# Differential-attention steps scheduled one projection slot earlier in each second-block layer, with the residual updates moved to match

A Trainium2 kernel in raw Bass, reviewed for correctness before it was run.

## The reference

~~~python
import math
import jax, jax.numpy as jnp
from jax import lax
import numpy as np
D_MODEL = 1024
BATCH = 1
SEQ = 512
DEPTH = 2
N_HEADS = 16
N_KV_HEADS = 4
HEAD_DIM = 64
GROUP = N_HEADS // N_KV_HEADS
ATTN_WIDTH = N_HEADS * HEAD_DIM
KV_WIDTH = N_KV_HEADS * HEAD_DIM
WINDOW = 128
BLOCK = 128
ATTN_IN = 2 * ATTN_WIDTH + 2 * KV_WIDTH
POOL_WIDTH = D_MODEL
POOL_WINDOWS = (2, 4, 8, 16)
N_POOL_GROUPS = len(POOL_WINDOWS)
POOL_GC = POOL_WIDTH // N_POOL_GROUPS
POOL_IN = 2 * POOL_WIDTH
N_MIXERS = 2
N_A = (DEPTH + 1) // 2
N_B = DEPTH // 2
EPS = 1e-6
def rmsnorm(x, g):
    xf = x.astype(jnp.float32)
    y = xf * lax.rsqrt(jnp.mean(xf * xf, axis=-1, keepdims=True) + EPS)
    return (y * g.astype(jnp.float32)).astype(x.dtype)
def swa_with_sinks(q, k, v, sinks):
    B, S = q.shape[0], q.shape[1]
    nb = S // BLOCK
    qb = q.reshape(B, nb, BLOCK, N_KV_HEADS, GROUP, HEAD_DIM)
    def band(t):
        tb = t.reshape(B, nb, BLOCK, N_KV_HEADS, HEAD_DIM)
        prev = jnp.pad(tb, ((0, 0), (1, 0), (0, 0), (0, 0), (0, 0)))[:, :-1]
        return jnp.concatenate([prev, tb], axis=2)
    kc, vc = band(k), band(v)
    s = jnp.einsum('bnqhgd,bnkhd->bnhgqk', qb, kc).astype(jnp.float32)
    s = s * (1.0 / math.sqrt(HEAD_DIM))
    qi = jnp.arange(BLOCK)[:, None]
    kj = jnp.arange(2 * BLOCK)[None, :]
    diff = qi + BLOCK - kj
    in_band = (diff >= 0) & (diff < WINDOW)
    not_pad = (jnp.arange(nb)[:, None, None] > 0) | (kj[None] >= BLOCK)
    valid = in_band[None] & not_pad
    s = jnp.where(valid[None, :, None, None], s, -jnp.inf)
    sink = sinks.astype(jnp.float32).reshape(N_KV_HEADS, GROUP)[:, :, None, None]
    m = jnp.maximum(jnp.max(s, axis=-1, keepdims=True), sink)
    p = jnp.exp(s - m)
    denom = jnp.sum(p, axis=-1, keepdims=True) + jnp.exp(sink - m)
    p = (p / denom).astype(v.dtype)
    o = jnp.einsum('bnhgqk,bnkhd->bnqhgd', p, vc)
    return o.reshape(B, S, ATTN_WIDTH)
def attn_layer(h, w_in, sinks, w_out):
    B, S, _ = h.shape
    proj = h @ w_in
    q, k, v, z = jnp.split(proj, [ATTN_WIDTH, ATTN_WIDTH + KV_WIDTH, ATTN_WIDTH + 2 * KV_WIDTH], axis=-1)
    q = q.reshape(B, S, N_KV_HEADS, GROUP, HEAD_DIM)
    k = k.reshape(B, S, N_KV_HEADS, HEAD_DIM)
    v = v.reshape(B, S, N_KV_HEADS, HEAD_DIM)
    o = swa_with_sinks(q, k, v, sinks)
    return (o * jax.nn.silu(z)) @ w_out
def multiscale_pool(u):
    B, S, _ = u.shape
    uf = u.astype(jnp.float32).reshape(B, S, N_POOL_GROUPS, POOL_GC)
    cs = jnp.pad(jnp.cumsum(uf, axis=1), ((0, 0), (1, 0), (0, 0), (0, 0)))
    outs = []
    for gi, w in enumerate(POOL_WINDOWS):
        c = cs[:, :, gi]
        lower = jnp.pad(c[:, :S + 1 - w], ((0, 0), (w - 1, 0), (0, 0)))
        count = jnp.minimum(jnp.arange(1, S + 1), w).astype(jnp.float32)[None, :, None]
        outs.append((c[:, 1:] - lower) / count - uf[:, :, gi])
    return jnp.stack(outs, axis=2).astype(u.dtype)
def pool_layer(h, w_in, w_mix, scale, w_out):
    B, S, _ = h.shape
    u, z = jnp.split(h @ w_in, [POOL_WIDTH], axis=-1)
    p = multiscale_pool(u)
    m = jnp.einsum('bsgc,gcd->bsgd', p, w_mix).reshape(B, S, POOL_WIDTH) * scale
    return (m * jax.nn.silu(z)) @ w_out
def first_inputs(seed: int = 0) -> dict:
    key = jax.random.key(seed)
    ks = jax.random.split(key, 12)
    out_scale = 1.0 / math.sqrt(2.0 * DEPTH)
    x = jax.random.normal(ks[0], (BATCH, SEQ, D_MODEL), jnp.float32)
    norm_g = 1.0 + 0.05 * jax.random.normal(ks[1], (DEPTH, D_MODEL), jnp.float32)
    attn_w_in = jax.random.normal(ks[2], (N_A, D_MODEL, ATTN_IN), jnp.float32) * D_MODEL ** -0.5
    attn_sinks = 0.5 * jax.random.normal(ks[3], (N_A, N_HEADS), jnp.float32)
    attn_w_out = jax.random.normal(ks[4], (N_A, ATTN_WIDTH, D_MODEL), jnp.float32) * ATTN_WIDTH ** -0.5 * out_scale
    pool_w_in = jax.random.normal(ks[5], (N_B, D_MODEL, POOL_IN), jnp.float32) * D_MODEL ** -0.5
    pool_w_mix = jax.random.normal(ks[6], (N_B, N_POOL_GROUPS, POOL_GC, POOL_GC), jnp.float32) * POOL_GC ** -0.5
    pool_scale = 1.0 + 0.1 * jax.random.normal(ks[7], (N_B, POOL_WIDTH), jnp.float32)
    pool_w_out = jax.random.normal(ks[8], (N_B, POOL_WIDTH, D_MODEL), jnp.float32) * POOL_WIDTH ** -0.5 * out_scale
    final_g = 1.0 + 0.05 * jax.random.normal(ks[9], (D_MODEL,), jnp.float32)
    return {"x": x, "norm_g": norm_g, "attn_w_in": attn_w_in, "attn_sinks": attn_sinks,
            "attn_w_out": attn_w_out, "pool_w_in": pool_w_in, "pool_w_mix": pool_w_mix,
            "pool_scale": pool_scale, "pool_w_out": pool_w_out, "final_g": final_g}
def first_block(x, norm_g, attn_w_in, attn_sinks, attn_w_out, pool_w_in, pool_w_mix,
              pool_scale, pool_w_out, final_g):
    for i in range(DEPTH):
        h = rmsnorm(x, norm_g[i])
        j = i // N_MIXERS
        if i % N_MIXERS == 0:
            y = attn_layer(h, attn_w_in[j], attn_sinks[j], attn_w_out[j])
        else:
            y = pool_layer(h, pool_w_in[j], pool_w_mix[j], pool_scale[j], pool_w_out[j])
        x = x + y.astype(x.dtype)
    return rmsnorm(x, final_g)
CHUNK = 64
Q_BLOCK = 128
ROPE_THETA = 10000.0
SB_HEAD_DIM = 64
SB_WIDTH = D_MODEL // 2
SB_HEADS = SB_WIDTH // SB_HEAD_DIM
DF_HEAD_DIM = 64
DF_WIDTH = D_MODEL - SB_WIDTH
DF_HEADS = DF_WIDTH // (2 * DF_HEAD_DIM)
MIX_WIDTH = SB_WIDTH + DF_WIDTH
PROJ_WIDTH = 3 * SB_WIDTH + 3 * DF_WIDTH
D_FF = 4 * D_MODEL
def rmsnorm_2(x, g):
    xf = x.astype(jnp.float32)
    y = xf * lax.rsqrt(jnp.mean(xf * xf, axis=-1, keepdims=True) + EPS) * g.astype(jnp.float32)
    return y.astype(x.dtype)
def rope(x, pos):
    d = x.shape[-1]
    inv = 1.0 / (ROPE_THETA ** (jnp.arange(0, d, 2, dtype=jnp.float32) / d))
    ang = pos.astype(jnp.float32)[:, None] * inv[None, :]
    ang = jnp.concatenate([ang, ang], axis=-1)
    shape = (1, x.shape[1]) + (1,) * (x.ndim - 3) + (d,)
    cos = jnp.cos(ang).reshape(shape)
    sin = jnp.sin(ang).reshape(shape)
    xf = x.astype(jnp.float32)
    x1, x2 = xf[..., : d // 2], xf[..., d // 2:]
    rot = jnp.concatenate([-x2, x1], axis=-1)
    return (xf * cos + rot * sin).astype(x.dtype)
def stick_breaking_attention(q, k, v):
    B, S, H, d = q.shape
    nb = S // Q_BLOCK
    scale = d ** -0.5
    kh = k.transpose(0, 2, 1, 3)
    vh = v.transpose(0, 2, 1, 3)
    qb = q.transpose(0, 2, 1, 3).reshape(B, H, nb, Q_BLOCK, d).transpose(2, 0, 1, 3, 4)
    kpos = jnp.arange(S)
    qpos = kpos.reshape(nb, Q_BLOCK)
    def block(args):
        qblk, qp = args
        z = jnp.einsum('bhqd,bhkd->bhqk', qblk, kh).astype(jnp.float32) * scale
        strict = kpos[None, :] < qp[:, None]
        log_beta = jax.nn.log_sigmoid(z)
        log_keep = jnp.where(strict, jax.nn.log_sigmoid(-z), 0.0)
        between = lax.cumsum(log_keep, axis=log_keep.ndim - 1, reverse=True) - log_keep
        w = jnp.where(strict, jnp.exp(log_beta + between), 0.0)
        return jnp.einsum('bhqk,bhkd->bhqd', w.astype(vh.dtype), vh)
    out = lax.map(block, (qb, qpos))
    return out.transpose(1, 0, 3, 2, 4).reshape(B, S, H * d)
def differential_attention(q, k, v, lam):
    B, S, H, _, d = q.shape
    dv = v.shape[-1]
    nb = S // Q_BLOCK
    scale = d ** -0.5
    kh = k.transpose(0, 2, 3, 1, 4)
    vh = v.transpose(0, 2, 1, 3)
    qb = q.transpose(0, 2, 3, 1, 4).reshape(B, H, 2, nb, Q_BLOCK, d).transpose(3, 0, 1, 2, 4, 5)
    kchunk = jnp.arange(S) // CHUNK
    qpos = jnp.arange(S).reshape(nb, Q_BLOCK)
    neg = jnp.finfo(jnp.float32).min
    def block(args):
        qblk, qp = args
        s = jnp.einsum('bhmqd,bhmkd->bhmqk', qblk, kh).astype(jnp.float32) * scale
        allowed = kchunk[None, :] <= (qp // CHUNK)[:, None]
        p = jax.nn.softmax(jnp.where(allowed, s, neg), axis=-1)
        attn = p[:, :, 0] - lam * p[:, :, 1]
        return jnp.einsum('bhqk,bhkd->bhqd', attn.astype(vh.dtype), vh)
    out = lax.map(block, (qb, qpos))
    return out.transpose(1, 0, 3, 2, 4).reshape(B, S, H, dv)
def second_inputs(seed: int = 0) -> dict:
    key = jax.random.key(seed)
    ks = jax.random.split(key, 14)
    f32 = jnp.float32
    out_scale = (2.0 * DEPTH) ** -0.5
    x = jax.random.normal(ks[0], (BATCH, SEQ, D_MODEL), f32)
    w_in = jax.random.normal(ks[1], (DEPTH, D_MODEL, PROJ_WIDTH), f32) * D_MODEL ** -0.5
    w_o = jax.random.normal(ks[2], (DEPTH, MIX_WIDTH, D_MODEL), f32) * (MIX_WIDTH ** -0.5) * out_scale
    attn_norm = 1.0 + 0.02 * jax.random.normal(ks[3], (DEPTH, D_MODEL), f32)
    subln_norm = 1.0 + 0.02 * jax.random.normal(ks[4], (DEPTH, 2 * DF_HEAD_DIM), f32)
    lam_q1 = 0.1 * jax.random.normal(ks[5], (DEPTH, DF_HEAD_DIM), f32)
    lam_k1 = 0.1 * jax.random.normal(ks[6], (DEPTH, DF_HEAD_DIM), f32)
    lam_q2 = 0.1 * jax.random.normal(ks[7], (DEPTH, DF_HEAD_DIM), f32)
    lam_k2 = 0.1 * jax.random.normal(ks[8], (DEPTH, DF_HEAD_DIM), f32)
    mlp_norm = 1.0 + 0.02 * jax.random.normal(ks[9], (DEPTH, D_MODEL), f32)
    w_ff1 = jax.random.normal(ks[10], (DEPTH, D_MODEL, D_FF), f32) * D_MODEL ** -0.5
    w_ff2 = jax.random.normal(ks[11], (DEPTH, D_FF, D_MODEL), f32) * (D_FF ** -0.5) * out_scale
    final_norm = 1.0 + 0.02 * jax.random.normal(ks[12], (D_MODEL,), f32)
    return {"x": x, "w_in": w_in, "w_o": w_o, "attn_norm": attn_norm,
            "subln_norm": subln_norm, "lam_q1": lam_q1, "lam_k1": lam_k1,
            "lam_q2": lam_q2, "lam_k2": lam_k2, "mlp_norm": mlp_norm,
            "w_ff1": w_ff1, "w_ff2": w_ff2, "final_norm": final_norm}
def second_block(x, w_in, w_o, attn_norm, subln_norm, lam_q1, lam_k1, lam_q2, lam_k2,
              mlp_norm, w_ff1, w_ff2, final_norm):
    B, S, _ = x.shape
    pos = jnp.arange(S)
    splits = np.cumsum([SB_WIDTH, SB_WIDTH, SB_WIDTH, DF_WIDTH, DF_WIDTH]).tolist()
    for l in range(DEPTH):
        h = rmsnorm_2(x, attn_norm[l])
        proj = jnp.einsum('bsd,de->bse', h, w_in[l])
        sb_q, sb_k, sb_v, df_q, df_k, df_v = jnp.split(proj, splits, axis=-1)
        sb_out = stick_breaking_attention(
            sb_q.reshape(B, S, SB_HEADS, SB_HEAD_DIM),
            sb_k.reshape(B, S, SB_HEADS, SB_HEAD_DIM),
            sb_v.reshape(B, S, SB_HEADS, SB_HEAD_DIM))
        lambda_init = 0.8 - 0.6 * math.exp(-0.3 * l)
        lam = (jnp.exp(jnp.sum(lam_q1[l].astype(jnp.float32) * lam_k1[l].astype(jnp.float32)))
               - jnp.exp(jnp.sum(lam_q2[l].astype(jnp.float32) * lam_k2[l].astype(jnp.float32)))
               + lambda_init)
        dq = rope(df_q.reshape(B, S, DF_HEADS, 2, DF_HEAD_DIM), pos)
        dk = rope(df_k.reshape(B, S, DF_HEADS, 2, DF_HEAD_DIM), pos)
        dvv = df_v.reshape(B, S, DF_HEADS, 2 * DF_HEAD_DIM)
        df_heads = differential_attention(dq, dk, dvv, lam)
        df_out = (rmsnorm_2(df_heads, subln_norm[l]) * (1.0 - lambda_init)).reshape(B, S, DF_WIDTH)
        mixed = jnp.concatenate([sb_out, df_out.astype(sb_out.dtype)], axis=-1)
        x = x + jnp.einsum('bse,ed->bsd', mixed, w_o[l])
        h = rmsnorm_2(x, mlp_norm[l])
        u = jnp.square(jax.nn.relu(jnp.einsum('bsd,df->bsf', h, w_ff1[l])))
        x = x + jnp.einsum('bsf,fd->bsd', u, w_ff2[l])
    return rmsnorm_2(x, final_norm)
def setup_inputs(seed=0):
    out = dict(first_inputs(seed))
    for name, value in second_inputs(seed + 1).items():
        if name != "x":
            out[name + "_2"] = value
    return out
def reference(
    x, norm_g, attn_w_in, attn_sinks, attn_w_out, pool_w_in, pool_w_mix, pool_scale, pool_w_out,
    final_g, w_in_2, w_o_2, attn_norm_2, subln_norm_2, lam_q1_2, lam_k1_2, lam_q2_2, lam_k2_2,
    mlp_norm_2, w_ff1_2, w_ff2_2, final_norm_2,
):
    x = first_block(
        x, norm_g, attn_w_in, attn_sinks, attn_w_out, pool_w_in, pool_w_mix, pool_scale,
        pool_w_out, final_g,
    )
    return second_block(
        x, w_in_2, w_o_2, attn_norm_2, subln_norm_2, lam_q1_2, lam_k1_2, lam_q2_2, lam_k2_2,
        mlp_norm_2, w_ff1_2, w_ff2_2, final_norm_2,
    )
_drawn_inputs = setup_inputs
def setup_inputs(seed=0):
    import zlib
    import numpy as np
    out = dict(_drawn_inputs(seed))
    spreads = {}
    factors = {'attn_sinks': 8.0,
     'attn_norm_2': 4.056,
     'subln_norm_2': 7.766,
     'lam_q2_2': 8.0,
     'mlp_norm_2': 3.682,
     'final_norm_2': 2.845}
    for name, (base, spread) in spreads.items():
        noise = np.random.default_rng([zlib.crc32(name.encode()), seed]).standard_normal(out[name].shape)
        drawn = base * np.exp(spread * noise) if base else spread * noise
        out[name] = __import__('jax').numpy.asarray(drawn.astype(out[name].dtype))
    for name, factor in factors.items():
        out[name] = (out[name] * factor).astype(out[name].dtype)
    return out
~~~

## The kernel before

This version passed the check below.

Parts that the change does not touch are left out, as marked.

~~~python
import math
from contextlib import ExitStack
import concourse.bass as bass
from concourse import mybir
F32 = mybir.dt.float32
F32R = mybir.dt.float32r
BF16 = mybir.dt.bfloat16
ALU = mybir.AluOpType
ACT = mybir.ActivationFunctionType
P = 128
EPS = 1e-6
NEG = -1e30
class Tally:
    def __init__(self):
        self.n = {}
    def take(self, name, k=1):
        before = self.n.get(name, 0)
        self.n[name] = before + k
        return before
def make_plan(depth):
    tally = Tally()
    def slot(kind, j, results, **more):
        return dict(kind=kind, j=j, t=tally.take("t"), r=tally.take("r", results), n=results, steps=[], **more)
    def use_in_place(step):
        k = step["op"]
        if k in ("swa_qk", "df_qk", "sb_qk", "stat"):
            step["zd"] = tally.take("z_done")
            step["z"] = tally.n.get("z", 0)
            if k != "sb_qk" or step["last"]:
                tally.take("z")
        if k in ("swa_t", "df_t", "sb_t", "df_f"):
            step["p0"] = tally.take("p0", 4 if k == "swa_t" else 1)
        if k in ("swa_pv", "df_pv") or k == "sb_pv" and step["i"] == 0:
            step["o"] = tally.take("o")
        elif k in ("sb_pv", "sb_o", "df_sq"):
            step["o"] = step["of"]["o"]
        return step
    def use(**step):
        return use_in_place(step)
    plan = {}
    tally.take("r", 8)
    attn = [slot("k", j, 1) for j in range(2)] + [slot("v", j, 2) for j in range(2)]
    attn += [slot("q", j, 1) for j in range(8)] + [slot("z", j, 1) for j in range(8)]
    attn += [slot("out", j, 1) for j in range(8)]
    plan["attn"] = attn
    for s in attn:
        s["operand"] = "M" if s["kind"] == "out" else "X"
    attn[4]["steps"].append(use(op="stat", columns=True))
    for i in range(10):
        for op, pair in (("swa_pv", i - 2), ("swa_qk", i), ("swa_t", i - 1)):
            if 0 <= pair < 8:
                attn[6 + i]["steps"].append(use(op=op, pair=pair))
    pool = [slot("pu", j, 1) for j in range(8)] + [slot("pz", j, 1) for j in range(8)]
    pool += [slot("mix", j, 4) for j in range(2)] + [slot("out", j, 1) for j in range(8)]
    plan["pool"] = pool
    for s in pool:
        s["operand"] = "M" if s["kind"] == "mix" else "X"
    pool[0]["steps"].append(use(op="stat"))
    for l in range(depth):
        s = []
        for name in ("df", "df", "sb", "sb"):
            half = len(s) // 6 % 2
            s += [slot(name + "k", 2 * half + j, 1) for j in range(2)]
            s += [slot(name + "q", 2 * half + j, 1) for j in range(2)]
            s += [slot(name + "v", 2 * half + j, 2) for j in range(2)]
        s += [slot("wo", j, 2, second=j >= 4) for j in range(8)]
        plan["layer", l] = s
        for x in s:
            x["operand"] = "X" if x["kind"] == "wo" else "M"
        s[0]["steps"].append(use(op="stat", columns=True, mid=l == 0))
        if l == 0:
            s[1]["steps"].append(use(op="stat", res=True))
        todo = []
        def at(position, **step):
            todo.append((position, step))
            return step
        for d in range(4):
            first = 4 * (5 + 3 * d)
            for i, when in enumerate((0, 2, 2)):
                at(first + when, op="df_qk", d=d, i=i)
            for i in range(3):
                at(first + 10 + i, op="df_t", d=d, i=i)
            out_ = at(first + 14, op="df_pv", d=d)
            at(first + 14, op="df_sq", d=d, of=out_)
            at(first + 18, op="df_f", d=d)
        for p in range(4):
            first = 4 * (18 + 2 * p)
            for i, when in enumerate((0, 2, 5)):
                at(first + when, op="sb_qk", p=p, i=i, last=p == 3 and i == 2)
            for i in range(5):
                at(first + 6 + i, op="sb_t", p=p, i=i)
            out_ = at(first + 11, op="sb_pv", p=p, i=0)
            at(first + 12, op="sb_o", p=p, of=out_)
        order = ["df_f", "df_t", "sb_t", "df_qk", "sb_qk", "df_pv", "sb_pv", "df_sq", "sb_o"]
        for position, step in sorted(todo, key=lambda x: (x[0], order.index(x[1]["op"]))):
            step["part"] = position % 4
            s[position // 4]["steps"].append(use_in_place(step))
        plan["ff_stat", l] = use(op="stat")
        plan["ff", l] = (tally.take("t", 64), tally.take("r", 64))
        plan["ff_free", l] = tuple(tally.n[k] for k in ("z", "p0", "o"))
    plan["last_stat"] = use(op="stat", columns=True)
    plan["o"] = tally.n["o"]
    plan["tiles"] = tally.n["t"]
    return plan
def build(nc, x, norm_g, attn_w_in, attn_sinks, attn_w_out, pool_w_in, pool_w_mix, pool_scale,
          pool_w_out, final_g, w_in_2, w_o_2, attn_norm_2, subln_norm_2, lam_q1_2, lam_k1_2,
          lam_q2_2, lam_k2_2, mlp_norm_2, w_ff1_2, w_ff2_2, final_norm_2, rope_table, out):
    S, D = x.shape[1], x.shape[2]
    KT = D // P
    NB = S // P
    DEPTH = w_in_2.shape[0]
    FF = w_ff1_2.shape[2]
    BLOCKS = FF // D
    SEVENS = BLOCKS - 1
    plan = make_plan(DEPTH)
    LAST_T = plan["tiles"]
    NS = S + NB
    POOL_W = (2, 4, 8, 16)
    PAD = max(POOL_W)
    ZOFF = {3: 0, 2: 512, 0: 896, 1: 1024}
    CHUNKS = [(0, 512, [3]), (512, 512, [2, 0]), (1024, 256, [1])]
    ORD = {3: 0, 2: 1, 0: 2, 1: 3}
    POOL_LOW = {0: range(18, 26), 1: range(18, 26)}
    G_NORM, G_FINAL, G_SCALE, G_ATTN, G_MLP, G_LAST, G_SUB = 0, 16, 24, 32, 48, 64, 72
    GROWS = G_SUB + DEPTH
    G_MID = GROWS
    with ExitStack() as ctx:
        def sb(name, shape, dt=F32, c=ctx):
            return c.enter_context(nc.sbuf_tensor(name, shape, dt))
        def sem(name):
            return ctx.enter_context(nc.semaphore(name))
        xT = sb("xT", [P, KT, S])
        XH, XL = sb("XH", [P, KT, S], F32R), sb("XL", [P, KT, S], F32R)
        MH, ML = sb("MH", [P, KT, S], F32R), sb("ML", [P, KT, S], F32R)
        operands = {"X": (XH, XL), "M": (MH, ML)}
        raw = sb("raw", [P, 2, KT * 256])
        WH, WL = sb("WH", [P, 4, KT * P], F32R), sb("WL", [P, 4, KT * P], F32R)
        ident = sb("ident", [P, P])
        mean_w = sb("mean_w", [P, P])
        eps_w = sb("eps_w", [P, P])
        mask_df = sb("mask_df", [P, 512])
        inv_n = sb("inv_n", [P, PAD])
        grow = sb("grow", [GROWS, P])
        gain = sb("gain", [P, GROWS + KT])
        sink = sb("sink", [P, 16])
        lamw = sb("lamw", [P, 64])
        lamd = sb("lamd", [P, 2 * DEPTH])
        lame = sb("lame", [P, 2 * DEPTH])
        neglam = sb("neglam", [P, DEPTH])
        sq = sb("sq", [P, 2, S])
        acc = sb("acc", [P, S])
        rstd, res_rstd, nt = sb("rstd", [P, NS]), sb("res_rstd", [P, NS]), sb("nt", [P, NS])
        small = sb("small", [P, 64])
        tb = sb("tb", [P, 2, S])
        lamv = tb[:, 0, 0:4 * DEPTH * 64].rearrange("p (v n) -> p v n", v=4)
        U = ctx.enter_context(nc.psum_tensor("U", [P, 2, 512], F32))
        Z = ctx.enter_context(nc.psum_tensor("Z", [P, 2048], F32))
        T = ctx.enter_context(nc.psum_tensor("T", [P, 512], F32))
        O = ctx.enter_context(nc.psum_tensor("O", [P, 512], F32))
        a0 = ExitStack()
        xin = sb("xin", [P, NB, D], c=a0)
        oraw = xin[:].rearrange("p a (b s) -> p (a b) s", s=S)
        q0 = sb("q0", [P, 4, S], c=a0)
        kd = sb("kd", [P, 4, S], c=a0)
        v0 = sb("v0", [P, NB, 256], c=a0)
        pr = sb("pr", [P, 2, 2 * 896], c=a0)
        pt0 = sb("pt0", [P, 2 * 896], c=a0)
        mask_sw = sb("mask_sw", [P, 256], c=a0)
        a0.close()
        a1 = ExitStack()
        pad = sb("pad", [P, 6, PAD + S], c=a1)
        pf = sb("pf", [P, 2, S], c=a1)
        sz = sb("sz", [P, KT, S], c=a1)
        acc_mid = sb("acc_mid", [P, S], c=a1)
        a1.close()
        a2 = ExitStack()
        resets = sb("resets", [P, S], c=a2)
        keys, queries, values = (sb(n, [P, 4, S], c=a2) for n in ("keys", "queries", "values"))
        qk = {"dfk": keys, "dfq": queries, "dfv": values, "sbk": keys, "sbq": queries, "sbv": values}
        W = sb("W", [P, 4, 1280], c=a2)
        cs = W[:, 3, 0:2 * S].rearrange("p (a n) -> p a n", a=2)
        pt = sb("pt", [P, 2, 1280], c=a2)
        unrotated = sb("unrotated", [P, S], c=a2)
        a2.close()
        a3 = ExitStack()
        sb("over_resets", [P, S], c=a3)
        TH, TL = sb("TH", [P, 4, 768], F32R, c=a3), sb("TL", [P, 4, 768], F32R, c=a3)
        EH = sb("EH", [P, 2, 1536], F32R, c=a3)
        sb("over_cs", [P, 1792], c=a3)
        EL = sb("EL", [P, 2, 1536], F32R, c=a3)
        a3.close()
        a3 = ExitStack()
        sb("under_token_sums", [P, 512 + 3072], c=a3)
        token_raw = sb("token_raw", [P, 4, 768], c=a3)
        sb("under_weight_sums", [P, 3072], c=a3)
        fourth_raw = sb("fourth_raw", [P, S], c=a3)
        sb("under_sums", [P, 1280], c=a3)
        sums_raw = sb("sums_raw", [P, 2, 1536], c=a3)
        a3.close()
        a4 = ExitStack()
        xf = sb("xf", [P, KT, S], c=a4)
        yrow = sb("yrow", [P, NB, D], c=a4)
        a4.close()
        in_landed = [sem("in_landed0"), sem("in_landed1")]
        gains_landed, par_landed = sem("gains_landed"), sem("par_landed")
        raw_landed = [sem("raw_landed0"), sem("raw_landed1")]
        cs_landed = sem("cs_landed")
        hi_done, lo_done, lo_pool_done = sem("hi_done"), sem("lo_done"), sem("lo_pool_done")
        psum_done, result_taken = sem("psum_done"), sem("result_taken")
        const_f, const_ready = sem("const_f"), sem("const_ready")
        mean_ready = sem("mean_ready")
        first_rstd_done, values_scaled = sem("first_rstd_done"), sem("values_scaled")
        gain_done, gain_ready = sem("gain_done"), sem("gain_ready")
        lam_dot, lam_exp = sem("lam_dot"), sem("lam_exp")
        normed_hi_ready, normed_ready = sem("normed_hi_ready"), sem("normed_ready")
        second_hi_ready, second_ready = sem("second_hi_ready"), sem("second_ready")
        xt_ready = sem("xt_ready")
        first_landed, first_hi_done, first_lo_done, xt_copied = (sem(n) for n in ("first_landed", "first_hi_done", "first_lo_done", "xt_copied"))
        sq_ready, acc_done = sem("sq_ready"), sem("acc_done")
        rsqrt_ready, rstd_done = sem("rsqrt_ready"), sem("rstd_done")
        z_done, z_free = sem("z_done"), sem("z_free")
        p0_done, p0_free = sem("p0_done"), sem("p0_free")
        o_done, o_free = sem("o_done"), sem("o_free")
        negm_ready, exp_done, probs_ready = sem("negm_ready"), sem("exp_done"), sem("probs_ready")
        sigmoid_ready, zo_ready = sem("sigmoid_ready"), sem("zo_ready")
        product_ready, pair_ready = sem("product_ready"), sem("pair_ready")
        mean_kept = sem("mean_kept")
        rope_shifted, rope_done, cosine_done = sem("rope_shifted"), sem("rope_done"), sem("cosine_done")
# ... lines 229 to 254 left out
        NORMS = 3 + 2 * DEPTH
        MID = 2
# ... lines 257 to 293 left out
        def swa_round(i):
            return 512 * i, min(512 * i + 512, 2 * 896)
        pool_tiles = [plan["layer", l][at]["t"] + 2 for l in range(DEPTH) for at in POOL_LOW[l]]
        last_round, second_round = ({(l, st["p"]): st for l in range(DEPTH) for s in plan["layer", l] for st in s["steps"]
                                     if st["op"] == "sb_qk" and st["i"] == i} for i in (2, 1))
# ... lines 299 to 404 left out
        def _(pool):
# ... lines 406 to 429 left out
            for s in range(NORMS):
# ... lines 431 to 444 left out
                if s in (MID + 1, MID + 3):
                    l = (s - MID - 1) // 2
                    if l == 0:
                        g.memset(resets[:], 1.0).then_inc(const_f, 1)
                        pool.wait_ge(const_f, 2)
                        g.affine_select(out=resets[:], in_=resets[:], compare_op=ALU.not_equal, fill=0.0, base=S - P - 1,
                                        pattern=[[-1, S]], channel_multiplier=1).then_inc(const_ready, 1)
                    for at in POOL_LOW[l]:
                        ws = plan["layer", l][at]
                        pool.wait_ge(sb_summed, 3 * (4 * l + (at - 18) // 2) + at % 2 + 1)
                        low_part(ws["t"] + 2)
                if s in (2, 4):
# ... lines 457 to 484 left out
        def _(act):
# ... lines 486 to 789 left out
            for l in range(DEPTH):
                for at, s in enumerate(plan["layer", l]):
                    t, j = s["t"], s["j"]
                    layer_slot(s, l, plan["layer", l][at - 1] if 1 <= at <= 17 else None)
                    if s["kind"] == "wo" and s["second"]:
                        for i in range(2):
# ... lines 796 to 902 left out
        def _(dve):
# ... lines 904 to 1014 left out
                    for m in range(2):
                        c = 32 + 2 * ORD[n] + m
                        last = v.tensor_tensor_reduce(weights(W[:, 2 if m else d % 2, :], n), scores(st, m, n), mask_df[:, 512 - P * (n + 1):512],
                                                      1.0, -3.0e38, ALU.add, ALU.max, small[:, c:c + 1])
                last.then_inc(z_free, 1)
                dve.wait_ge(z_free, st["z"] + 1)
                c0, c1 = ((0, 2), (2, 6), (6, 8))[i]
                v.tensor_scalar(small[:, c0:c1], small[:, 32 + c0:32 + c1], -1.0, None, ALU.mult).then_inc(negm_ready, 1)
            def df_combine(d, l):
                dve.wait_ge(exp_done, 16 + 3 * (4 * l + d + 1))
                after(v.reciprocal(small[:, 24:32], small[:, 16:24]))
                after(v.scalar_tensor_tensor(out=small[:, 8:12], in0=small[:, 16:24:2], scalar=neglam[:, l:l + 1],
                                             in1=small[:, 25:32:2], op0=ALU.mult, op1=ALU.mult))
                for _, _, blocks in CHUNKS:
                    for n in blocks:
                        i = v.scalar_tensor_tensor(out=weights(W[:, d % 2, :], n), in0=weights(W[:, 2, :], n), scalar=small[:, 8 + ORD[n]:9 + ORD[n]],
                                                   in1=weights(W[:, d % 2, :], n), op0=ALU.mult, op1=ALU.add)
                    i.then_inc(df_weights_ready, 1)
            def df_mean(st, l):
                n = 4 * l + st["d"] + 1
                dve.wait_ge(sub_squares_ready, n)
                after(v.tensor_scalar(small[:, 44:48], small[:, 40:44], 1.0 / P, EPS, ALU.mult, ALU.add))
                v.tensor_copy(small[:, 48:52], small[:, 44:48]).then_inc(sub_ms_ready, 1)
            def df_norm(st, l):
                n = 4 * l + st["d"] + 1
                lam_init = 0.8 - 0.6 * math.exp(-0.3 * l)
                dve.wait_ge(sub_ms_ready, n)
                dve.wait_ge(sub_rsqrt_ready, n)
                after(v.tensor_tensor(small[:, 56:60], small[:, 52:56], small[:, 52:56], ALU.mult))
                after(v.tensor_tensor(small[:, 56:60], small[:, 56:60], small[:, 44:48], ALU.mult))
                after(v.tensor_scalar(small[:, 56:60], small[:, 56:60], -0.5, 1.5, ALU.mult, ALU.add))
                after(v.tensor_tensor(small[:, 56:60], small[:, 56:60], small[:, 52:56], ALU.mult))
                after(v.scalar_tensor_tensor(out=small[:, 56:60], in0=small[:, 56:60], scalar=1.0 - lam_init,
                                             in1=small[:, 24:32:2], op0=ALU.mult, op1=ALU.mult))
                for m in range(NB):
                    i = v.tensor_scalar(tb[:, 1, m * P:(m + 1) * P], O[:, m * P:(m + 1) * P], small[:, 56 + ORD[m]:57 + ORD[m]], None, ALU.mult)
                i.then_inc(df_out_ready, 1)
                dve.wait_ge(df_out_ready, n)
                dve.sem_inc(o_free, 1)
            def df_low(st, l):
                count["mh"] += 1
                dve.wait_ge(second_hi_ready, count["mh"])
                j = 4 + st["d"]
                v.scalar_tensor_tensor(out=XL[:, j, :], in0=T[:], scalar=gain[:, G_SUB + l:G_SUB + l + 1],
                                       in1=XH[:, j, :].bitcast(F32), op0=ALU.mult, op1=ALU.subtract).then_inc(second_ready, 1)
                dve.wait_ge(second_ready, count["mh"])
                dve.sem_inc(p0_free, 1)
            def df_evict(st):
                dve.wait_ge(p0_done, st["p0"] + 1)
                c0, cn, _ = CHUNKS[st["i"]]
                v.tensor_copy(pt[:, st["d"] % 2, c0:c0 + cn], T[:, 0:cn]).then_inc(p0_free, 1)
            def sb_guard(st, l):
                n = 3 * (4 * l + st["p"]) + st["i"] + 1
                dve.wait_ge(softplus_ready, n)
                e = round_weights(st)
                v.scalar_tensor_tensor(out=e, in0=round_scores(st), scalar=0.0, in1=e, op0=ALU.max, op1=ALU.add).then_inc(sb_guarded, 1)
            def sb_logs(st, l):
                n = 3 * (4 * l + st["p"]) + st["i"] + 1
                dve.wait_ge(sb_guarded, n)
                if n == 1:
                    dve.wait_ge(const_ready, 2)
                for b in CHUNKS[st["i"]][2]:
                    for head in range(2):
                        w, z0, z1 = sb_buffer(st["p"], head), ZOFF[b], ZOFF[b] + P * (b + 1)
                        last = v.tensor_tensor_scan(rev(w, z0, z1), rev(resets, S - z1 + z0, S), rev(w, z0, z1), -NEG, ALU.mult, ALU.add)
                last.then_inc(sb_summed, 1)
                dve.wait_ge(sb_summed, n)
                e = round_weights(st)
                v.tensor_tensor(e, round_scores(st), e, ALU.subtract).then_inc(sb_logs_ready, 1)
                if st["last"]:
                    dve.wait_ge(sb_logs_ready, n)
                    dve.sem_inc(z_free, 1)
            def sb_evict(st):
                dve.wait_ge(p0_done, st["p0"] + 1)
                head, c0, cn = sb_t_part(st["i"])
                v.tensor_copy(pt[:, head, c0:c0 + cn], T[:, 0:cn]).then_inc(p0_free, 1)
            def sb_low(st):
                count["mh"] += 1
                dve.wait_ge(second_hi_ready, count["mh"])
                v.tensor_tensor(XL[:, st["p"], :], O[:], XH[:, st["p"], :].bitcast(F32), ALU.subtract).then_inc(second_ready, 1)
                dve.wait_ge(second_ready, count["mh"])
                dve.sem_inc(o_free, 1)
            def residual(k0):
                dve.wait_ge(rstd_done, 1)
                for kt in (k0, k0 + 1):
                    v.scalar_tensor_tensor(out=xT[:, kt, :], in0=xT[:, kt, :], scalar=gain[:, G_FINAL + kt:G_FINAL + kt + 1],
                                           in1=res_rstd[:, 0:S], op0=ALU.mult, op1=ALU.mult).then_inc(xt_ready, 1)
            def layer_slot(s, l, at, before, low_here):
                sb_qk, df_qk, df_t = steps_of(s, "sb_qk"), steps_of(s, "df_qk"), steps_of(s, "df_t")
                if sb_qk or steps_of(s, "sb_t"):
                    finish(before, l)
                    for st in steps_of(s, "sb_t"):
                        if st["i"] == 3:
                            sb_evict(st)
                    if low_here:
                        conv(s["t"] + 2)
                    if len(sb_qk) == 2:
                        sb_guard(sb_qk[0], l)
                        sb_logs(sb_qk[0], l)
                        for st in steps_of(s, "df_f"):
                            df_low(st, l)
                        if s["n"] == 2:
                            take(s, 0, l)
                        sb_guard(sb_qk[1], l)
                        take(s, s["n"] - 1, l)
                        sb_logs(sb_qk[1], l)
                    elif sb_qk:
                        for st in steps_of(s, "sb_o"):
                            sb_low(st)
                        if s["n"] == 2:
                            take(s, 0, l)
                        sb_guard(sb_qk[0], l)
                        sb_logs(sb_qk[0], l)
                    return
                if before:
                    free_bank(before, l)
                if df_qk:
                    df_max(df_qk[0], l)
                    finish(before, l)
                    if s["n"] == 2:
                        take(s, 0, l)
                    df_max(df_qk[1], l)
                    df_max(df_qk[2], l)
                    conv(s["t"] + 2)
                    for st in steps_of(s, "df_sq"):
                        df_mean(st, l)
                        df_norm(st, l)
                    return
                if at in df_mix[l]:
                    conv(s["t"] + 2)
                    if before["kind"] in ("dfk", "dfq"):
                        cosine(before)
                    df_combine(df_mix[l][at], l)
                    for st in steps_of(s, "df_f"):
                        df_low(st, l)
                    finish(before, l)
                    return
                value_tile = s["kind"][-1] == "v"
                if low_here and not value_tile:
                    conv(s["t"] + 2)
                if value_tile and before["kind"] in ("dfk", "dfq"):
                    cosine(before)
                    take(s, 0, l)
                    for st in df_t:
                        if st["i"] == 1:
                            df_evict(st)
                finish(before, l)
                if value_tile:
                    take(s, 0, l)
                    conv(s["t"] + 2)
                if l == 0 and at in (2, 3, 4):
                    residual((0, 2, 4)[at - 2])
                for st in df_t:
                    if st["i"] == 1 and not (value_tile and before["kind"] in ("dfk", "dfq")):
                        df_evict(st)
                for st in steps_of(s, "df_sq"):
                    df_mean(st, l)
                    df_norm(st, l)
                for st in steps_of(s, "sb_o"):
                    sb_low(st)
                if l == 0 and at == 7:
                    residual(6)
            df_mix = {l: {i + 1: st["d"] for i, x in enumerate(plan["layer", l]) for st in x["steps"] if st["op"] == "df_qk" and st["i"] == 2}
                      for l in range(DEPTH)}
            t_last = {(st["op"], l, st.get("d", st.get("p"))): st["p0"] for l in range(DEPTH) for x in plan["layer", l]
                      for st in x["steps"] if st["op"] in ("df_t", "sb_t")}
            weights_read = {(l, d): t_last["df_t", l, d - 2] if d > 1 else t_last["sb_t", l - 1, 3] if l else 0
                            for l in range(DEPTH) for d in range(4)}
            dve.wait_ge(gain_done, 1)
            v.tensor_copy(gain[:, 0:GROWS], Z[:, 0:GROWS]).then_inc(gain_ready, 1)
            dve.wait_ge(gain_ready, 1)
            v.tensor_tensor(gain[:, G_MID:G_MID + KT], gain[:, G_FINAL:G_FINAL + KT], gain[:, G_ATTN:G_ATTN + KT], ALU.mult)
            def first_lo(kt):
                count["xh"] += 1
                dve.wait_ge(normed_hi_ready, count["xh"])
                v.scalar_tensor_tensor(out=XL[:, kt, :], in0=x_bank(kt), scalar=gain[:, G_NORM + kt:G_NORM + kt + 1],
                                       in1=XH[:, kt, :].bitcast(F32), op0=ALU.mult, op1=ALU.subtract).then_inc(normed_ready, 1)
            def first_copy(kt):
                v.tensor_copy(xT[:, kt, :], x_bank(kt)).then_inc(result_taken, 1)
            def first_half(k0):
                src, shape = raw_view(0)
                k = slice(k0, k0 + KT // 2)
                lo, hi = w_slot(WL, 0, shape)[:, k, :], w_slot(WH, 0, shape)[:, k, :].bitcast(F32)
                if k0 == 0:
                    dve.wait_ge(first_landed, 16)
                    dve.wait_ge(first_hi_done, 1)
                    v.tensor_tensor(lo, src[:, k, :], hi, ALU.subtract).then_inc(first_lo_done, 1)
                else:
                    dve.wait_ge(raw_landed[0], 16)
                    dve.wait_ge(hi_done, 1)
                    v.tensor_tensor(lo, src[:, k, :], hi, ALU.subtract).then_inc(lo_done, 1)
            for kt in range(KT):
                first_lo(kt)
                if kt == 0:
                    first_copy(0)
                    first_half(0)
                elif kt == 3:
                    first_half(KT // 2)
            conv(1)
            for kt in range(1, 4):
                first_copy(kt)
            dve.wait_ge(result_taken, 4)
            dve.wait_ge(xt_copied, 4)
            dve.sem_inc(result_taken, 4)
            dve.wait_ge(const_ready, 1)
            def lambdas():
                dve.wait_ge(par_landed, 16 * len(common))
                for l in range(DEPTH):
                    for i in range(2):
                        c = slice(64 * l, 64 * l + 64)
                        v.tensor_tensor_reduce(lamw[:], lamv[:, 2 * i, c], lamv[:, 2 * i + 1, c], 1.0, 0.0, ALU.mult, ALU.add,
                                               lamd[:, 2 * l + i:2 * l + i + 1]).then_inc(lam_dot, 1)
                        dve.wait_ge(lam_dot, 2 * l + i + 1)
            def add_x(ps, kt, last, r):
                i = v.tensor_tensor(xT[:, kt, :], xT[:, kt, :], ps, ALU.add)
                i.then_inc(result_taken, 1)
                if last:
                    dve.wait_ge(result_taken, r + 1)
            def gated(i):
                dve.wait_ge(sigmoid_ready, i + 1)
                dve.wait_ge(zo_ready, i + 1)
                v.tensor_tensor(oraw[:, i, :], sq[:, i % 2, :], oraw[:, i, :], ALU.mult).then_inc(product_ready, 1)
            def silu_scale(i):
                dve.wait_ge(sigmoid_ready, 8 + i + 1)
                after(v.scalar_tensor_tensor(out=sz[:, i, :], in0=tb[:, i % 2, :], scalar=gain[:, G_SCALE + i:G_SCALE + i + 1],
                                             in1=sq[:, i % 2, :], op0=ALU.mult, op1=ALU.mult))
            for s in plan["attn"]:
                t, j, kind, r = s["t"], s["j"], s["kind"], s["r"]
                def tiles_before():
                    if j:
                        gated(j - 1)
                    if j >= 2:
                        low(oraw[:, j - 2, :], j - 2)
                if kind == "z" and not s["steps"]:
                    tiles_before()
                swa_steps(s)
                if kind == "z" and s["steps"]:
                    tiles_before()
                swa_scores_ahead(s)
                rb = rstd[:, 0:S]
                if kind == "q" and j == 0:
                    for st in s["steps"]:
                        stat(st)
                        dve.sem_inc(first_rstd_done, 1)
                        dve.wait_ge(result_taken, r)
                        v.tensor_tensor(kd[:, 0, :], kd[:, 0, :], rb, ALU.mult)
                ps = result(r)
                if kind == "k":
                    for g in range(2):
                        src = slice(64 * g, 64 * g + 64)
                        for half in range(2):
                            dst = slice(64 * half, 64 * half + 64)
                            i = v.tensor_copy(kd[dst, 2 * j + g, :], U[src, r % 2, :])
                    i.then_inc(result_taken, 1)
                elif kind == "v":
                    for i in range(2):
                        ps = result(r + i)
                        n = 2 * j + i
                        v.tensor_copy(v0[:, n, :], ps[:, 0:256]).then_inc(result_taken, 1)
                    if j == 0:
                        lambdas()
                    else:
                        dve.wait_ge(lam_exp, 1)
                        for l in range(DEPTH):
                            lam_init = 0.8 - 0.6 * math.exp(-0.3 * l)
                            v.scalar_tensor_tensor(out=neglam[:, l:l + 1], in0=lame[:, 2 * l + 1:2 * l + 2], scalar=-lam_init,
                                                   in1=lame[:, 2 * l:2 * l + 1], op0=ALU.add, op1=ALU.subtract)
                elif kind == "q":
                    v.scalar_tensor_tensor(out=q0[:, j % 4, :], in0=ps, scalar=0.125, in1=rb, op0=ALU.mult, op1=ALU.mult).then_inc(result_taken, 1)
                    if s["steps"] and j == 0:
                        for g in range(1, 4):
                            v.tensor_tensor(kd[:, g, :], kd[:, g, :], rb, ALU.mult)
                elif kind == "z":
                    v.tensor_tensor(tb[:, j % 2, :], ps, rb, ALU.mult).then_inc(result_taken, 1)
                    if j == 7:
                        low(oraw[:, 6, :], 6)
                        gated(7)
                        dve.wait_ge(product_ready, 8)
                        low(oraw[:, 7, :], 7)
                elif kind == "out":
                    add_x(ps, j, True, r)
                    prep_lo(G_NORM + 8, j)
            def pooled(j):
                w = POOL_W[j // 2]
                u = pad[:, j % 2, PAD:]
                dve.wait_ge(pair_ready, j + 1)
                dve.wait_ge(product_ready, 8 + j)
                src, sh = 2 + j % 2, 2
                while sh < w:
                    dst = 5 if src == 4 else 4
                    after(v.tensor_tensor(pad[:, dst, PAD:], pad[:, src, PAD:], pad[:, src, PAD - sh:PAD + S - sh], ALU.add))
                    src, sh = dst, 2 * sh
                head = pad[:, src, PAD:PAD + w]
                after(v.scalar_tensor_tensor(out=head, in0=head, scalar=float(w), in1=inv_n[:, 0:w], op0=ALU.mult, op1=ALU.mult))
                if j >= 2:
                    dve.wait_ge(second_ready, 8 + j - 1)
                v.scalar_tensor_tensor(out=pf[:, j % 2, :], in0=pad[:, src, PAD:], scalar=1.0 / w, in1=u,
                                       op0=ALU.mult, op1=ALU.subtract).then_inc(product_ready, 1)
            after(v.memset(pad[:, :, 0:PAD], 0.0))
            for s in plan["pool"]:
                t, j, kind, r = s["t"], s["j"], s["kind"], s["r"]
                i = j + 8 * (kind == "pz")
                if kind in ("pu", "pz") and 2 <= i <= 9:
                    low(pf[:, i % 2, :], i - 2)
                if kind in ("pu", "pz") and 1 <= i <= 8:
                    pooled(i - 1)
                if kind == "pz" and j:
                    silu_scale(j - 1)
                if kind != "mix":
                    conv(t + 2)
                for st in s["steps"]:
                    stat(st)
# ... lines 1327 to 1405 left out
            for l in range(DEPTH):
                for at, s in enumerate(plan["layer", l]):
                    if s["kind"] == "dfk" and s["j"] == 0:
                        dve.wait_ge(cs_landed, 16 * (l + 1))
                    before = plan["layer", l][at - 1] if 1 <= at <= 17 else None
                    layer_slot(s, l, at, before, at not in POOL_LOW[l] and not s.get("second"))
                    if at >= 17:
                        finish(s, l)
                t0, r0 = plan["ff", l]
# ... lines 1415 to 2029 left out
INPUTS = ["x", "norm_g", "attn_w_in", "attn_sinks", "attn_w_out", "pool_w_in", "pool_w_mix", "pool_scale",
          "pool_w_out", "final_g", "w_in_2", "w_o_2", "attn_norm_2", "subln_norm_2", "lam_q1_2", "lam_k1_2",
          "lam_q2_2", "lam_k2_2", "mlp_norm_2", "w_ff1_2", "w_ff2_2", "final_norm_2"]
def kernel(**inputs):
# ... lines 2034 to 2038 left out
    for name in INPUTS:
        a = np.ascontiguousarray(inputs[name])
        arrays["in_" + name] = a
        args.append(nc.dram_tensor("in_" + name, a.shape, mybir.dt.from_np(a.dtype), kind="ExternalInput").ap())
# ... lines 2043 to 2048 left out
    args.append(nc.dram_tensor("in_rope_table", table.shape, mybir.dt.float32, kind="ExternalInput").ap())
    args.append(nc.dram_tensor("out_x", inputs["x"].shape, mybir.dt.float32, kind="ExternalOutput").ap())
# ... lines 2051 to 2053 left out
~~~

## The change

The change starts each differential head one projection slot earlier, so its scores, softmax, transposes, value product and final transpose fill slots nearer to the tiles that produce their operands. This leaves more room before the stick-breaking steps begin at slot 18. Slots 4 and 7 now hold score work on the Vector engine, so the layer-0 residual updates move to slots 2, 3, 6 and 9, which have spare Vector time.

~~~diff
--- before.py
+++ after.py
@@ -74,9 +74,9 @@
         def at(position, **step):
             todo.append((position, step))
             return step
         for d in range(4):
-            first = 4 * (5 + 3 * d)
+            first = 4 * (4 + 3 * d)
             for i, when in enumerate((0, 2, 2)):
                 at(first + when, op="df_qk", d=d, i=i)
             for i in range(3):
                 at(first + 10 + i, op="df_t", d=d, i=i)
@@ -1161,20 +1161,20 @@
                 finish(before, l)
                 if value_tile:
                     take(s, 0, l)
                     conv(s["t"] + 2)
-                if l == 0 and at in (2, 3, 4):
-                    residual((0, 2, 4)[at - 2])
+                if l == 0 and at in (2, 3):
+                    residual((0, 2)[at - 2])
                 for st in df_t:
                     if st["i"] == 1 and not (value_tile and before["kind"] in ("dfk", "dfq")):
                         df_evict(st)
                 for st in steps_of(s, "df_sq"):
                     df_mean(st, l)
                     df_norm(st, l)
                 for st in steps_of(s, "sb_o"):
                     sb_low(st)
-                if l == 0 and at == 7:
-                    residual(6)
+                if l == 0 and at in (6, 9):
+                    residual(4 if at == 6 else 6)
             df_mix = {l: {i + 1: st["d"] for i, x in enumerate(plan["layer", l]) for st in x["steps"] if st["op"] == "df_qk" and st["i"] == 2}
                       for l in range(DEPTH)}
             t_last = {(st["op"], l, st.get("d", st.get("p"))): st["p0"] for l in range(DEPTH) for x in plan["layer", l]
                       for st in x["steps"] if st["op"] in ("df_t", "sb_t")}
~~~

## The check

The check is the build for the chip, then a run in the instruction-level simulator with its race detector on. The run must end, and the outputs must be finite and agree with the reference within bounds. The ways it can end:

A. it passes
B. a data race: two accesses to the same memory (SBUF, PSUM or DRAM) that nothing orders, a PSUM bank conflict among them
C. a semaphore race: a wait that different increments can meet, or an increment or clear that is not ordered with a wait and can change what the wait sees
D. deadlock or hang: instructions wait on each other for ever, whether the build finds the cycle, the simulator stops, or the run times out
E. NaN or inf turns up in an output or on the way
F. wrong values: finite, but they differ from the reference by more than the check allows
G. a read of memory that was never written or still holds another tile's data, or an access out of bounds
H. the build refuses the kernel: no space, an operand or instruction that the hardware rules do not allow, or a check of the builder such as low-precision accumulation
I. the chip stops the program with an error

## The review, before the run

**New placement.** A layer's slots are dfk 0-1, dfq 2-3, dfv 4-5, dfk 6-7, dfq 8-9, dfv 10-11, sbk 12-13, sbq 14-15, sbv 16-17, then 18-23 and wo 24-31. With `first = 4 * (4 + 3 * d)` the steps for d = 0..3 land as follows:
- `df_qk`: slots 4, 7, 10, 13 (were 5, 8, 11, 14).
- `df_mix` entries, at `i + 1`: slots 5, 8, 11, 14.
- `df_t` i=1: slots 6, 9, 12, 15.
- `df_pv` and `df_sq`: slots 7, 10, 13, 16.
- `df_f` (`first + 18` = 34, 46, 58, 70): slots 8, 11, 14, 17 (were 9, 12, 15, 18).

**Vector dispatch of each step.** `layer_slot` has four exclusive paths, and each handles only some step kinds.
- `df_qk` has its own branch, which also runs `df_mean` and `df_norm` for the `df_sq` in slots 7, 10 and 13. Safe.
- `df_sq` in slot 16 and `df_t` i=1 in slots 6, 9, 12 and 15 reach the last path, which handles both. Safe.
- `df_f` is handled in two places only: the two-`sb_qk` branch and the `at in df_mix[l]` branch. Slots 8, 11 and 14 are in `df_mix`.
- Slot 17 has no `sb_qk`, `sb_t` or `df_qk`, and is not in `df_mix` (5, 8, 11, 14). It falls to the last path, which has loops for `df_t`, `df_sq` and `sb_o` but none for `df_f`.

Previously d=3's `df_f` sat in slot 18 beside two `sb_qk` steps, and that branch called `df_low`. Now no visible line calls `df_low` for d=3, in either layer.

**What the missing call costs.** `df_low` increments `second_ready` and then does `dve.sem_inc(p0_free, 1)`, which releases the single PSUM tensor `T`. The plan still gives the step a `p0`, and the TensorE schedule still carries it.

`swa_t` takes 8 × 4 = 32 uses of `T`. Layer 0's df steps take 12 + 4 = 16, numbers 32 to 47, with d=3's `df_f` as number 47. The first `sb_t` (position 78, slot 19 part 2) is number 48. A wait for 48 releases can see at most 47.

Later releases come from evicting `sb_t` results, which TensorE cannot produce until it passes that wait. `sb_evict` then waits on `p0_done`, and all engines stall. Head 3's low part in `XL[:, 7, :]` is also never written, so `second_ready` is short for the wo tiles, but the run should stop before that matters.

**A second doubtful place.** Slots 5 and 11 are value tiles with n=2, and the mix path has no `take(s, 0, l)`. That is tolerable if `finish` takes every outstanding result, as wo slots 26-31 suggest.

Slot 11 also runs `df_low` before `finish(before, l)`. TensorE reaches `df_f` at part 2, probably beside the second result, which needs slot 10's second bank. If `free_bank` does not release that bank and the transpose comes behind TensorE's wait for it, the two engines wait on each other here already. Its body is not shown.

**Checked and found safe.**
- Rope before scores: d=0 uses the query of slot 2, finished by Vector in slot 3 before slot 4's `df_max`. d=2 uses slot 8's query, finished in slot 9.
- `keys`, `queries` and `values` are overwritten by sb tiles from slot 12 on, and the df readers only moved earlier.
- The spacing of three slots between heads is unchanged, so reuse of `W[:, d % 2]`, `W[:, 2]` and `pt` keeps its distance.
- Residual: k0 = 0, 2, 4, 6 run once each at slots 2, 3, 6, 9, all on the last path. The eight `xt_ready` increments remain, well before wo at slot 24.
- `conv(s["t"] + 2)` is still called once per slot in slots 4 to 17.
- Arithmetic and shapes are unchanged, with no new numeric risk.

**Least trusted place:** the last path of the Vector `layer_slot` at slot 17, which receives a `df_f` it does not handle.

A 3%, B 4%, C 1%, D 86%, E 1%, F 3%, G 1%, H 1%, I 0%.

Forecast: D

## The result

The version deadlocked.

~~~text
DeadlockException: Deadlock detected!
simulate(): machine quiescent with 33 timeline(s) still parked — deadlock:
  core 0 I-10034: parked on DeviceAcquire { device: Engine { engine: PE, component: WAIT_STAGE }, role: OTHER, parts: DeviceParts { mask: 65535, mode: 0 } }
  core 0 I-10034: parked on SemWait { wait: SyncWait { sync_type: semaphore, id: 137, ant_name: Some("p0_free"), wait_mode: sem_ge_imm, wait_value: Some(48), wait_reg: None }, receive_overhead_ns: 29 }
  core 0 I-10035: parked on DeviceAcquire { device: Engine { engine: PE, component: WAIT_STAGE }, role: OTHER, parts: DeviceParts { mask: 65535, mode: 0 } }
  core 0 I-10036: parked on DeviceAcquire { device: Engine { engine: PE, component: WAIT_STAGE }, role: OTHER, parts: DeviceParts { mask: 65535, mode: 0 } }
  core 0 I-10037: parked on DeviceAcquire { device: Engine { engine: PE, component: WAIT_STAGE }, role: OTHER, parts: DeviceParts { mask: 65535, mode: 0 } }
  core 0 I-10038: parked on DeviceAcquire { device: Engine { engine: PE, component: WAIT_STAGE }, role: OTHER, parts: DeviceParts { mask: 65535, mode: 0 } }
  core 0 I-10039: parked on DeviceAcquire { device: Engine { engine: PE, component: WAIT_STAGE }, role: OTHER, parts: DeviceParts { mask: 65535, mode: 0 } }
  core 0 I-10040: parked on DeviceAcquire { device: Engine { engine: PE, component: WAIT_STAGE }, role: OTHER, parts: DeviceParts { mask: 65535, mode: 0 } }
  core 0 I-10041: parked on DeviceAcquire { device: Engine { engine: PE, component: WAIT_STAGE }, role: OTHER, parts: DeviceParts { mask: 65535, mode: 0 } }
  core 0 I-134: parked on SemWait { wait: SyncWait { sync_type: semaphore, id: 109, ant_name: Some("lo_pool_done"), wait_mode: sem_ge_imm, wait_value: Some(4), wait_reg: None }, receive_overhead_ns: 0 }
  core 0 I-1681: parked on SemWait { wait: SyncWait { sync_type: semaphore, id: 136, ant_name: Some("p0_done"), wait_mode: sem_ge_imm, wait_value: Some(49), wait_reg: None }, receive_overhead_ns: 8 }
  core 0 I-1683: parked on DeviceAcquire { device: Engine { engine: Activation, component: WAIT_STAGE }, role: OTHER, parts: DeviceParts { mask: 65535, mode: 0 } }
  core 0 I-1685: parked on DeviceAcquire { device: Engine { engine: Activation, component: WAIT_STAGE }, role: OTHER, parts: DeviceParts { mask: 65535, mode: 0 } }
  core 0 I-1687: parked on DeviceAcquire { device: Engine { engine: Activation, component: WAIT_STAGE }, role: OTHER, parts: DeviceParts { mask: 65535, mode: 0 } }
  core 0 I-1689: parked on DeviceAcquire { device: Engine { eng
~~~

## The repair

A later version passed the same check. Against the failing version:

~~~diff
--- before.py
+++ after.py
@@ -1166,18 +1166,20 @@
                     residual((0, 2)[at - 2])
                 for st in df_t:
                     if st["i"] == 1 and not (value_tile and before["kind"] in ("dfk", "dfq")):
                         df_evict(st)
                 for st in steps_of(s, "df_sq"):
                     df_mean(st, l)
                     df_norm(st, l)
                 for st in steps_of(s, "sb_o"):
                     sb_low(st)
+                for st in steps_of(s, "df_f"):
+                    df_low(st, l)
                 if l == 0 and at in (6, 9):
                     residual(4 if at == 6 else 6)
             df_mix = {l: {i + 1: st["d"] for i, x in enumerate(plan["layer", l]) for st in x["steps"] if st["op"] == "df_qk" and st["i"] == 2}
                       for l in range(DEPTH)}
             t_last = {(st["op"], l, st.get("d", st.get("p"))): st["p0"] for l in range(DEPTH) for x in plan["layer", l]
                       for st in x["steps"] if st["op"] in ("df_t", "sb_t")}
             weights_read = {(l, d): t_last["df_t", l, d - 2] if d > 1 else t_last["sb_t", l - 1, 3] if l else 0
                             for l in range(DEPTH) for d in range(4)}
             dve.wait_ge(gain_done, 1)
~~~

## Why

**The lines at fault.** The line `first = 4 * (4 + 3 * d)` moves every differential head one slot earlier, and the Vector engine's `layer_slot` has no call for one of the moved steps in its new slot.

The final transpose of a head, `df_f`, sits at position `first + 18`. For d=0..3 that is now 34, 46, 58 and 70, so slots 8, 11, 14 and 17. Before the change it was 38, 50, 62 and 74, so slots 9, 12, 15 and 18.

In the failing version `layer_slot` runs `df_low` in two places only. One is the branch with two `sb_qk` steps, and the other is the branch `if at in df_mix[l]`. The `df_mix` slots are now 5, 8, 11 and 14, which cover heads 0 to 2.

Head 3 has no following head whose `df_mix` slot could carry its `df_f`. It was served earlier because slot 18 holds two `sb_qk` steps, at positions 72 and 74. Slot 17 has no `sb_qk`, `sb_t` or `df_qk`, and it is not in `df_mix`. It therefore takes the last path, which has loops for `df_t`, `df_sq` and `sb_o` but none for `df_f`.

**The arithmetic.** `df_low` ends with `dve.sem_inc(p0_free, 1)`, which releases `T`. The plan numbers the uses of `T` through `p0`:
- The attention layer takes 8 × 4 = 32, numbers 0 to 31.
- Layer 0 takes 12 for `df_t` and 4 for `df_f`, numbers 32 to 47. Head 3's `df_f` at position 70 is number 47.
- The first `sb_t` of layer 0, at position 78 in slot 19, is number 48.

In plan order, TensorE has head 3's `df_f` in slot 17 and the first `sb_t` in slot 19. The release between them belongs to the Vector engine's slot 17, and no such instruction was issued.

TensorE therefore waits for `p0_free` to reach 48 while at most 47 releases have been made. This is I-10034 on PE, with `wait_value: Some(48)`. I-1681 waits for `p0_done` to reach 49, which is the completion of use 48. That is a follow-on wait, because use 48 cannot start. The root is a missing increment that no instruction will ever make.

**The repair.** It adds `for st in steps_of(s, "df_f"):` and `df_low(st, l)` to the last path. In both layers this loop fires only at slot 17, because every other `df_f` slot returns from an earlier branch.

It is a cure and does not merely silence the check. The call also writes `XL[:, 7, :]`, raises `second_ready`, and advances `count["mh"]`, which later `sb_low` calls use in their waits. Raising `p0_free` alone would have left that low part unwritten (not run).

The `first` line and the moved `residual` calls are unchanged in the passing version. The residual moves have nothing to do with the deadlock. The `first` line exposes the gap and is sound once every branch serves its steps.

**Not settled.** The message is cut off, so the Vector engine's own parked instruction is not identified. Neither the engine of I-134 nor the code that raises `lo_pool_done` is printed. A follow-on stall is likely there, but it is not shown. Layer 1 had the same gap, but the run stopped in layer 0.

## On a chip

It would also hang a chip: the wait for 48 on `p0_free` has no instruction left that can run and satisfy it, whatever the timing. This rests on the code's counts and on the Trainium skill's page "Debugging Trainium Hangs", which names unsatisfiable semaphore waits as a usual cause; no chip run is shown.

## The review in hindsight

The review was right in letter, place and number. The deciding step was to list the new slot of every `df_f` and match it against the exclusive branches: "It falls to the last path, which has loops for `df_t`, `df_sq` and `sb_o` but none for `df_f`." The count then gave "A wait for 48 releases can see at most 47", which is the wait value in the message.

One detail names no engine. The review says "`sb_evict` then waits on `p0_done`". In the printed Vector code `sb_evict` runs only for `st["i"] == 3`. That is use 51 for the first pair, so it would wait for 52. The shown waiter wants 49, the completion of the `sb_t` with i=0, which the printed Vector code does not evict.

The second doubt, that slot 11 might block because `df_low` runs before `finish`, did not come true. TensorE's wait at 48 lies past that slot in layer 0, and the repaired version keeps that order and passes.

## What to carry to other kernels

When a schedule moves steps to other slots, list each step's new slot and check, on every engine, that the branch taken there serves that kind of step. Look hardest at the first and last item of a pipeline: the last one has no successor to share a branch with and may have been served only by where it happened to land. For a single buffer guarded by a done and a free semaphore, number its uses in plan order and confirm one release for each before the next wait.
